# A change to a kernel

A Trainium2 kernel in raw Bass for eight cores. Each change is traced through the code before it is run; then its result is given, and at the end why.

## The inputs

From the reference program:

~~~python
D_MODEL = 2048
BATCH = 8
SEQ = 2048
DEPTH = 1
MIX_WIDTH = D_MODEL
POOL_WIDTH = D_MODEL // 2
POOL_WINDOWS = (2, 4, 8, 16)
POOL_GROUP = POOL_WIDTH // len(POOL_WINDOWS)
RET_WIDTH = MIX_WIDTH - POOL_WIDTH
RET_HEADS = 4
RET_HEAD_DIM = RET_WIDTH // RET_HEADS
RET_CHUNK = 128
ROPE_BASE = 10000.0
D_FF = -(-8 * D_MODEL // (3 * 256)) * 256
IN_WIDTH = POOL_WIDTH + 4 * RET_WIDTH
N_MOD = 6
EPS = 1e-6
kernel_name = 'hybrid_pool_retention_encoder_block'
def setup_inputs(seed: int = 0) -> dict:
    key = jax.random.key(seed)
    ks = jax.random.split(key, 20)
    f32 = jnp.float32
    L = DEPTH
    def nrm(k, shape, fan_in):
        return jax.random.normal(k, shape, f32) * (fan_in ** -0.5)
    base = np.log(-np.log(1.0 - 2.0 ** (-5.0 - np.arange(RET_HEADS)))).astype(np.float32)
    return {
        'x': jax.random.normal(ks[0], (BATCH, SEQ, D_MODEL), f32),
        'c': jax.random.normal(ks[1], (BATCH, D_MODEL), f32),
        'w_ada': nrm(ks[2], (L, D_MODEL, N_MOD * D_MODEL), D_MODEL),
        'b_ada': 0.02 * jax.random.normal(ks[3], (L, N_MOD * D_MODEL), f32),
        'norm1_g': 1.0 + 0.02 * jax.random.normal(ks[4], (L, D_MODEL), f32),
        'w_in': nrm(ks[5], (L, D_MODEL, IN_WIDTH), D_MODEL),
        'pool_w': nrm(ks[6], (L, len(POOL_WINDOWS), POOL_GROUP, POOL_GROUP), POOL_GROUP),
        'pool_scale': 1.0 + 0.02 * jax.random.normal(ks[7], (L, POOL_WIDTH), f32),
        'ret_decay_fwd': jnp.asarray(base)[None, :] + 0.05 * jax.random.normal(ks[8], (L, RET_HEADS), f32),
        'ret_decay_bwd': jnp.asarray(base)[None, :] + 0.05 * jax.random.normal(ks[9], (L, RET_HEADS), f32),
        'w_out': nrm(ks[10], (L, MIX_WIDTH, D_MODEL), MIX_WIDTH),
        'norm2_g': 1.0 + 0.02 * jax.random.normal(ks[11], (L, D_MODEL), f32),
        'w_gate': nrm(ks[12], (L, D_MODEL, D_FF), D_MODEL),
        'w_up': nrm(ks[13], (L, D_MODEL, D_FF), D_MODEL),
        'w_down': nrm(ks[14], (L, D_FF, D_MODEL), D_FF),
        'final_g': 1.0 + 0.02 * jax.random.normal(ks[15], (D_MODEL,), f32),
    }
~~~

## The kernel

This version passes the check below. Parts that the changes do not touch are left out, as marked.

~~~python
import numpy as np
import concourse.bass as bass
import concourse.mybir as mybir
from concourse.bass_utils import run_bass_kernel_spmd
F32 = mybir.dt.float32
BF16 = mybir.dt.bfloat16
U8 = mybir.dt.uint8
ALU = mybir.AluOpType
AF = mybir.ActivationFunctionType
AX = mybir.AxisListType
S = 2048
D = 2048
KC = 16
DFF = 5632
NFC = 44
NCH = 16
NH = 4
DH = 256
EPS = 1e-6
NCORES = 8
NDS = 6
NJP = NFC // 2
LN16 = -2.772588722239781
class Tally:
    def __init__(self, nc):
        self.nc = nc
        self.handle = {}
        self.count = {}
        self.value = {}
        self.final = False
    def sem(self, name):
        if name not in self.handle:
            self.handle[name] = self.nc.alloc_semaphore(name)
        return self.handle[name]
    def done(self, name, *event, by=1):
        h = self.sem(name)
        self.count[name] = self.count.get(name, 0) + by
        if event:
            if self.final:
                assert self.value[event] == (name, self.count[name]), event
            else:
                assert event not in self.value, event
                self.value[event] = (name, self.count[name])
        return h, by
    def landed(self, name, *event):
        return self.done(name, *event, by=16)
    def at(self, *event):
        if not self.final:
            return None, 1
        name, v = self.value[event]
        return self.handle[name], v
class Waits:
    def __init__(self, e):
        self.e = e
        self.top = {}
    def wait_ge(self, sem, v):
        if self.top.get(id(sem), 0) < v:
            self.top[id(sem)] = v
            self.e.wait_ge(sem, v)
class Count:
    def wait_ge(self, *a, **k):
        return self
    then_inc = matmul = transpose = activation = tensor_copy = tensor_tensor = tensor_scalar = wait_ge
    scalar_tensor_tensor = reciprocal = reduce_sum = memset = dma_start = wait_ge
class Arena:
    def __init__(self, nc, nbytes):
        self.t = nc.alloc_sbuf_tensor("arena", [128, nbytes], U8)
        self.n = nbytes
        self.off = 0
    def take(self, n):
        o = self.off
        self.off += (n + 63) // 64 * 64
        assert self.off <= self.n, f"SBUF arena overflow {self.off}>{self.n}"
        return o
    def at(self, off, shape, dtype, parts=128):
        esz = 2 if dtype == BF16 else 4
        ne = int(np.prod(shape))
        assert off + ne * esz <= self.n
        ap = self.t[0:parts, off:off + ne * esz].bitcast(dtype)
        if len(shape) == 2:
            ap = ap.rearrange("p (a b) -> p a b", b=shape[1])
        elif len(shape) == 3:
            ap = ap.rearrange("p (a b c) -> p a b c", b=shape[1], c=shape[2])
        return ap
    def alloc(self, shape, dtype, parts=128):
        esz = 2 if dtype == BF16 else 4
        return self.at(self.take(int(np.prod(shape)) * esz), shape, dtype, parts)
def v256(ap):
    return ap.rearrange("p (a b) -> p a b", b=256)
def v512(ap):
    return ap.rearrange("p (a b) -> p a b", b=512)
WIN_ORDER = [("p", 3), ("p", 2), ("p", 1), ("p", 0)] + [(c, h) for h in range(NH) for c in ("k", "v", "q", "g")]
WIN_BASE = {"p": 0, "q": 1024, "k": 2048, "v": 3072, "g": 4096}
WIN_SLOT = ["W0", "W1", "A0", "W1", "A0", "W0", "W1", "A0", "W0", "W1", "A0", "W0", "W1", "A0", "W0", "W1", "A0", "W0", "W1", "A0"]
SHIFT_SLOT = ["W2", "A1", "KVa", "KVb", "W2", "A1", "KVa", "W2"]
LANES = [(v, col) for v in (3, 4, 2) for col in range(KC)]
WO_ORDER = (0, 1, 3, 2, 4, 5, 6, 7)
GU_SEQ = [(0, 0), (0, 2), (0, 3), (1, 0), (1, 2), (1, 3), (0, 1), (1, 1)] + [(jp, tt) for jp in range(2, NJP) for tt in range(4)]
class Plan:
    def __init__(self):
        self.steps = []
        self.freed = {b: None for b in range(8)}
        self.ngrp = 0
        self.grp_of = {}
        self.v_grp = {}
        self.g_grp = {}
        self.rope_of = {}
        self.s32_of = {}
        self.slab_end = {}
        self.tile_end = {}
        self.late = []
        self.kdt_used = {}
        self.cast_of = {}
        self.ns32 = 0
        self.nrope = 0
        self.ncs = 0
        self.nlane = 0
        self.nada = 0
        self.nwin = 0
        self.nstg = 0
        self.stat_used = {}
        self.nstat = 0
        self.opening()
        self.pools()
        self.heads()
        self.outproj()
        self.gateup()
        self.down()
    def add(self, *step):
        self.steps.append(step)
    def bank(self, b, *emptied_by):
        prior, self.freed[b] = self.freed[b], emptied_by
        return prior
    def stat(self, *used_by):
        s_ = self.nstat % 16
        self.nstat += 1
        prior, self.stat_used[s_] = self.stat_used.get(s_), used_by
        return s_, prior
    def grp(self, key, tile):
        g = self.ngrp
        self.ngrp += 1
        self.slab_end[key] = ("grp", g)
        self.tile_end[tile] = ("grp", g)
        return g, g % 3, self.bank(g % 3, "ev", g)
    def mod_slab(self, v, cb, bank):
        self.add("mod", v, cb, bank, self.bank(bank, "modT", v) if cb == 0 else None)
    def ada_load(self):
        if self.nada < 8:
            self.add("adaload", self.nada)
            self.nada += 1
    def lane_load(self):
        if self.nlane < len(LANES):
            self.add("laneload", self.nlane)
            self.nlane += 1
    def mod_jobs(self):
        for cb in range(8):
            self.mod_slab(0, cb, 3)
            if cb != 3:
                self.ada_load()
            yield
        for i in range(len(LANES)):
            self.add("laneA", i)
            yield
            self.add("laneB", i)
            self.lane_load()
            yield
    def mod_step(self):
        if self.nmod < 8 + 2 * len(LANES):
            next(self.jobs)
            self.nmod += 1
    def xload(self, m):
        self.add("xload", m)
    def norm(self, m):
        self.add("nrm", m, *self.stat("xn", m))
    def xtr(self, m):
        if m < NCH:
            self.add("xtr", m, self.bank(4, "hT", m, 0), self.bank(5, "hT", m, 1))
    def norm_ahead(self, m):
        if m < NCH:
            self.norm(m)
            if m + 4 < NCH:
                self.xload(m + 4)
    def prefetch(self, upto):
        while self.nwin < min(upto, len(WIN_ORDER)):
            self.add("winload", self.nwin)
            self.nwin += 1
    def pool_group(self, gi, fc, tt):
        g, b, fr = self.grp(("p", gi), tt)
        self.grp_of["p", gi, fc, tt] = g
        self.add("pgrp", gi, fc, tt, g, b, fr)
    def pool_win(self, gi, fc):
        for part in range(max(1, gi) if gi != 1 else 2):
            self.add("pwin", gi, fc, part)
            yield
    def pool_lin(self, gi):
        for tt in range(4):
            k = self.nstg
            self.nstg += 1
            bk = [4 + (2 * (k + 1) + dc) % 4 for dc in range(2)]
            self.add("plin", gi, tt, k, bk, [self.bank(bk[dc], "plev", gi, tt, dc) for dc in range(2)])
            yield
    def tables(self):
        self.add("tab0")
        for h in range(NH):
            for item in range(5):
                self.add("tab", h, item)
                yield
    def opening(self):
        self.add("init")
        for cb in range(8):
# ... lines 211 to 223 left out
        self.nmod = 0
# ... lines 225 to 230 left out
        after = {0: (4,), 1: (5,), 2: (6, 7)}
# ... lines 232 to 253 left out
    def pools(self):
        tabs = self.tables()
        self.prefetch(4)
        for _ in range(4):
            self.mod_step()
        def stream_a():
            yield from self.pool_win(3, 1)
            yield from self.pool_lin(3)
            self.add("pwload", 1)
            yield from self.pool_win(2, 0)
            yield from self.pool_win(2, 1)
            yield from self.pool_lin(2)
            self.add("pwload", 0)
        sa_ = stream_a()
        order = [(1, fc, tt) for fc in range(2) for tt in range(4)] + [(0, fc, tt) for tt in range(4) for fc in range(2)]
        for i, (gi, fc, tt) in enumerate(order):
            if i % 2 == 1 and self.nmod < 8:
                self.mod_step()
            if i == 3:
                self.add("cload")
            self.pool_group(gi, fc, tt)
            next(sa_, None)
            if tt % 2 == 0:
# ... lines 277 to 286 left out
        for _ in sa_:
# ... lines 288 to 290 left out
        self.pool_tile_end = dict(self.tile_end)
        for tt in range(4):
            self.add("shift", tt)
        self.add("cact")
        for _ in range(3):
            self.lane_load()
    def cs_load(self):
        if self.ncs < 8 * NH:
            self.add("csload", self.ncs)
        self.ncs += 1
    def rope(self, c, h):
        for tt in range(4):
            i = self.nrope
            self.nrope += 1
            self.rope_of[i] = (c, h, tt)
            self.add("ropeA", c, h, tt, i, *self.grp((c, h), tt))
            yield
            self.add("ropeB", c, h, tt, i, *self.grp((c, h), tt))
            self.cs_load()
            yield
    def vals(self, h):
        for n2 in range(NCH // 2):
            g = self.grp(("v", h), n2 // 2)
            self.v_grp[h, n2] = g[0]
            self.add("vgrp", h, n2, *g)
            yield
    def gates(self, h):
        for tt in range(4):
            for fc in range(2):
                g = self.grp(("g", h), tt)
                self.g_grp[h, tt] = g[0]
                self.add("ggrp", h, tt, fc, *g)
                yield
    def flush(self):
        while self.late:
            self.add(*self.late.pop(0))
    def k_tr(self, h, ns_, dirn):
        j = (ns_[0] // 2) % 2
        self.add("ktr", h, ns_, dirn, self.bank(7, "kdt", h, dirn, ns_[-1]), self.kdt_used.get(j))
        for n in ns_:
            self.cast_of[h, dirn, n, "kdt"] = ("kdt", h, dirn, ns_[-1])
    def k_delta(self, h, n, dirn, first, bank):
        i = self.ns32
        self.ns32 += 1
        self.s32_of[i] = (h, dirn, n)
        self.add("kdelta", h, n, dirn, first, bank, i, self.cast_of[h, dirn, n, "kdt"], self.bank(bank, "S", i))
        self.kdt_used[(n // 2) % 2] = ("kdmm", h, dirn, n)
        self.late.append(("kcast", h, n, dirn, i))
    def bchain(self, h):
        prev = None
        for pr in [(14, 15), (12, 13), (10, 11), (8, 9), (6, 7), (4, 5), (2, 3), (1,), None]:
            if prev is not None:
                for q_, n in enumerate(sorted(prev, reverse=True)):
                    self.k_delta(h, n, "b", n == NCH - 1, 6 - q_)
            if pr is not None:
                self.k_tr(h, pr, "b")
                prev = pr
            else:
                self.k_tr(h, (0, 1), "f")
            yield
# ... lines 351 to 367 left out
    def alternate(self, ga, gb, lead=0, on_first=None):
        for _ in range(lead):
            next(ga)
            yield
        live = [gb, ga] if lead else [ga, gb]
        while live:
            for g in list(live):
                for _ in range(2):
                    try:
                        next(g)
                    except StopIteration:
                        live.remove(g)
                        if on_first is not None and len(live) == 1:
                            on_first()
                        break
                    yield
    def produce(self, gen, cons, rate):
        acc = 0.0
        while True:
            self.flush()
            try:
                next(gen)
            except StopIteration:
                return
            self.rounds += 1
            if (self.nmod - 8) * 108 < (self.rounds - 17) * 96:
                self.mod_step()
            acc += rate
            while acc >= 1.0:
                acc -= 1.0
                next(cons, None)
    def heads(self):
        def stream_b():
            for gi in (1, 0):
                yield from self.pool_win(gi, 0)
                yield from self.pool_win(gi, 1)
                for _ in range(2):
                    yield
                yield from self.pool_lin(gi)
        def both(a, b):
            for g in (a, b):
                for _ in g:
                    yield
        self.rounds = 0
# ... lines 412 to 424 left out
            self.produce(self.alternate(self.rope("q", h), self.gates(h), 4, lambda p_=pos: self.prefetch(p_ + 6)),
                         both(self.bchain(h), self.ocons), 0.8125)
            pos += 4
        while self.nmod < 8 + 2 * len(LANES):
            self.mod_step()
        self.add("a2")
    def outproj(self):
        self.live = True
        def out_round():
            if not self.live:
                return
            self.flush()
            if next(self.ocons, "end") == "end":
                self.live = False
        for i in WO_ORDER:
            self.add("woload", i)
        self.add("ctload", 0)
        self.add("x1load", 0)
        self.add("ctload", 1)
        self.add("x1load", 1)
        self.add("bcast", 2, [(0, self.bank(0, "bc", 2, 0)), (1, self.bank(1, "bc", 2, 1)),
                              (0, self.bank(0, "bc", 2, 2)), (1, self.bank(1, "bc", 2, 3))])
        out_round()
        while self.qdone < 0:
            out_round()
        late = None
        k = 0
        direct = False
        self.direct = {}
        for m in range(NCH):
            for db in range(4):
                self.flush()
                self.add("wout", m, db, k, k % 3, self.bank(k % 3, "wo", m, db))
                k += 1
                if late is not None and db == 0:
                    self.add("n2late", m - 1, late)
                    late = None
                if m > 0 and db in (1, 3):
                    if db == 1:
                        direct = not self.live and m - 1 >= 8
                    self.norm2_b(m - 1, db // 2, 3, direct)
                elif self.live:
                    out_round()
                    if m + 1 < NCH:
                        while self.qdone < m + 1:
                            out_round()
            s_, prior = self.stat("xn2", m)
            self.add("n2", m, s_, prior)
            late = s_
            if m + 2 < NCH:
                self.add("x1load", m + 2)
            if m % 2 == 1 and m // 2 + 2 < 8:
                self.add("ctload", m // 2 + 2)
            if m in (13, 14):
                self.add("preload", m - 13)
            if m == 7:
                assert not self.live
                self.add("h2load", 0)
        self.add("h2load", 1)
        self.add("n2late", NCH - 1, late)
    def norm2_b(self, m, half, b, direct):
        self.direct[m] = direct
        self.add("n2tr", m, half, b, direct, self.bank(b, "h2e", m, half))
    def ring_load(self, kind, key):
        k = len(self.ring)
        self.ring.append(key)
        self.add("ringload", k, kind, key)
        return k
# ... lines 493 to 496 left out
        def lanes():
            for cb in range(8):
                k = self.ring_load("ada", ("ada5", cb))
                for t_ in range(2):
                    self.add("glane", 2 * cb + t_, k, t_)
                    self.ring_end[k] = ("modT", 5, 2 * cb + t_)
                    yield
# ... lines 504 to 568 left out
def build_nc():
    nc = bass.Bass("TRN2", target_bir_lowering=False)
    def din(name, shape, dt=F32):
        return nc.dram_tensor(name, shape, dt, kind="ExternalInput").ap()
    x = din("x", [S, D])
    cT = din("cT", [128, KC])
    crow = din("crow", [D])
    w_ada = din("w_ada", [48, 128, 4096])
    b_ada = din("b_ada", [128, 6 * KC])
# ... lines 578 to 592 left out
    out = nc.dram_tensor("out", [S, D], F32, kind="ExternalOutput").ap()
    catT = nc.dram_tensor("catT", [8, 128, KC - 2, 256], BF16).ap()
    wsc = nc.dram_tensor("wsc", [4 * NDS, 128, 4096], BF16).ap()
    x1d = nc.dram_tensor("x1d", [S, D], F32).ap()
    h2d = nc.dram_tensor("h2d", [NCH, 128, KC * 128], BF16).ap()
    actd = nc.dram_tensor("actd", [4, 128, NFC * 512], BF16).ap()
    ar = Arena(nc, 207 * 1024)
    PS = [nc.alloc_psum_tensor(f"ps{i}", [128, 512], F32) for i in range(8)]
    PSB = [p[:, :].bitcast(BF16) for p in PS]
# ... lines 602 to 610 left out
    cact = ar.alloc((KC,), BF16)
    bT = ar.alloc((6, KC), F32)
    modT = ar.alloc((6, KC), F32)
# ... lines 614 to 622 left out
    o_W = [ar.take(8192) for _ in range(3)]
    o_X = ar.take(16384)
    o_hT = ar.take(65536)
    o_KV0 = ar.take(16384)
    o_CS = ar.take(8192)
# ... lines 628 to 635 left out
    L = S + 16
    LB = (L * 4 + 63) // 64 * 64
# ... lines 638 to 643 left out
    slab = {n_: ar.at(o_, (4096,), BF16) for n_, o_ in slab_at.items()}
    SC1 = [ar.at(o_, (4096,), BF16) for o_ in o_up + [o_sa, o_sb, o_po, o_W[2]]]
    c_bc = ar.at(o_X + 12288, (D,), BF16)
    junk = c_bc
    xh = [ar.at(o_X + i * 4096, (D,), BF16) for i in range(3)]
    hT = [ar.at(o_hT + t * 16384, (KC, 512), BF16) for t in range(4)]
    xt = [ar.at(o_, (D,), F32) for o_ in (o_KV0, o_KV0 + 8192, o_CS, o_RT)]
    c_in = ar.at(o_KV0 + 8192, (D,), F32)
    upad = [ar.at(o_, (L,), F32) for o_ in o_up]
    sa, sb = ar.at(o_sa, (L,), F32), ar.at(o_sb, (L,), F32)
    pooledT = ar.at(o_po, (2, S), BF16)
    stg = [ar.at(o_stg + i * 2048, (2, 2, 256), BF16) for i in range(2)]
    pw = [ar.at(o_pw + i * 1024, (2, 256), BF16) for i in range(2)]
    lane = [ar.at(o_, (2048,), BF16) for o_ in (o_W[2], o_W[2] + 4096, o_X + 8192)]
    kT = [ar.at(o_, (2, S), BF16) for o_ in (o_KV0, o_KV1)]
    vtok = [ar.at(o_ + 8192, (NCH, DH), BF16) for o_ in (o_KV0, o_KV1)]
    csb = [ar.at(o_CS + i * 4096, (2, 512), F32) for i in range(2)]
# ... lines 661 to 673 left out
    rstg = [ar.at(o_MISC + 11776 + i * 1024, (2, 256), BF16) for i in range(3)]
    assert o_MISC + 11776 + 3072 <= o_KV1
    b1 = modT[:, 0, :]
    wo = [ar.at(o_, (4096,), BF16) for o_ in (o_W[0], o_W[2], o_W[1], o_KV0 + 8192, o_CS, o_hT, o_hT + 8192, o_hT + 16384)]
    o_x1 = o_hT + 3 * 8192
    x1 = [ar.at(o_x1 + i * 8192, (D,), F32) for i in range(3)]
    g1_bc = ar.at(o_hT + 6 * 8192, (D,), F32)
# ... lines 681 to 699 left out
    plan = Plan()
    T = Tally(nc)
    done, landed, at = T.done, T.landed, T.at
    g_last = plan.slab_end["g", NH - 1]
    def st(s_, i):
        return stat[:, 4 * s_ + i:4 * s_ + i + 1]
    def nslab(jg):
        return min(8, NFC - jg * 8)
    def gu_slab(which, ld):
        return v256(pre[which] if ld is None else wo[ld[which] % 5])
    def tensor(e):
        w = Waits(e)
        def group(key, g, b, fr, fc, tt):
            if fr:
                w.wait_ge(*at(*fr))
            w.wait_ge(*at("win", *key))
            sl = v256(slab[WIN_SLOT[WIN_ORDER.index(key)]])
            for kc in range(KC):
                ins = e.matmul(PS[b][:, :], lhsT=sl[:, kc, fc * 128:(fc + 1) * 128], rhs=hT[tt][:, kc, :],
                               start=(kc == 0), stop=(kc == KC - 1))
            ins.then_inc(*done("pe", "grp", g))
        def shifted(tt):
            w.wait_ge(*at("sh", tt, 14))
            w.wait_ge(*at("sh", tt, 15))
        for kind, *a in plan.steps:
            if kind == "mod":
                v, cb, b, fr = a
                w.wait_ge(*at("cact1"))
                w.wait_ge(*at("ada", v, cb))
                if fr:
                    w.wait_ge(*at(*fr))
                sl = v256(SC1[cb] if v == 1 else slab[SHIFT_SLOT[cb]])
                for i in range(2):
                    for kc in range(KC):
                        ins = e.matmul(PS[b][:, 2 * cb + i:2 * cb + i + 1], lhsT=sl[:, kc, i * 128:(i + 1) * 128], rhs=cact[:, kc:kc + 1],
                                       start=(kc == 0), stop=(kc == KC - 1))
                ins.then_inc(*done("pe", "modmm", v, cb))
            elif kind == "xtr":
                m, *frs = a
# ... lines 739 to 815 left out
            elif kind == "outmm":
# ... lines 817 to 829 left out
                for i, (l_, r_) in enumerate(terms):
                    ins = e.matmul(PS[5][:, 0:256], lhsT=l_, rhs=r_, start=(i == 0), stop=(i == len(terms) - 1))
                ins.then_inc(*done("pe", "omm", h, n))
            elif kind == "outtr":
                h, n, fr = a
# ... lines 835 to 839 left out
                ins.then_inc(*done("pe", "otr", h, n))
            elif kind == "bcast":
                v, banks = a
                w.wait_ge(*at("modT", v, KC - 1))
                for q_, (b, fr) in enumerate(banks):
                    w.wait_ge(*at(*fr))
                    for i in range(4):
# ... lines 847 to 850 left out
            elif kind == "wout":
                m, db, k, b, fr = a
                mo = (m % 2) * 128
                w.wait_ge(*at("wo", db * 2))
                w.wait_ge(*at("wo", db * 2 + 1))
                w.wait_ge(*at("ct", m // 2))
                w.wait_ge(*at("ot", NH - 1, m))
                w.wait_ge(*at(*fr))
                for kc in range(KC):
# ... lines 860 to 915 left out
    def scalar(e):
        w = Waits(e)
        for kind, *a in plan.steps:
# ... lines 919 to 953 left out
            elif kind == "tab0":
                w.wait_ge(*at("dec"))
                e.activation(out=lg, in_=dec_sb, func=AF.Exp).then_inc(*done("act", "lg0"))
                w.wait_ge(*at("lg"))
                e.activation(out=cdec, in_=lg, func=AF.Exp, scale=128.0).then_inc(*done("act", "cdec"))
            elif kind == "tab":
                h, item = a
# ... lines 961 to 966 left out
                else:
                    o, i_ = kd[:, 4 * (item - 3) + h:4 * (item - 3) + h + 1], tm[:, 0:1]
                e.activation(out=o, in_=i_, func=AF.Exp).then_inc(*done("act", "tab", h, item))
            elif kind == "cact":
                w.wait_ge(*at("cin"))
                w.wait_ge(*at("modmm", 0, 7))
                e.activation(out=c_bc, in_=c_in, func=AF.Silu).then_inc(*done("act", "cbc"))
            elif kind == "shift":
                t, = a
                w.wait_ge(*at("modT", 0))
                w.wait_ge(*at(*plan.pool_tile_end[t]))
                for kc in range(2, KC, 3):
                    e.activation(out=hT[t][:, kc, :], in_=hT[t][:, kc, :], func=AF.Identity, bias=b1[:, kc:kc + 1]).then_inc(*done("act", "sh", t, kc))
            elif kind == "vgrp":
                h, n2, g, b, _ = a
                w.wait_ge(*at("grp", g))
                if h >= 2:
                    w.wait_ge(*at("omm", h - 2, NCH - 1))
                elif h == 0:
                    w.wait_ge(*at("cbc"))
                e.activation(out=vtok[h % 2][:, n2 * 2:n2 * 2 + 2, :], in_=PS[b][:, :].rearrange("p (a b) -> p a b", b=256),
                             func=AF.Copy).then_inc(*done("act", "ev", g))
            elif kind == "ggrp":
                h, tt, fc, g, b, _ = a
# ... lines 991 to 993 left out
                else:
                    w.wait_ge(*at("ot", h - 1, NCH - 1))
                e.activation(out=sgT[:, fc, tt * 512:(tt + 1) * 512], in_=PS[b][:, :], func=AF.Silu).then_inc(*done("act", "ev", g))
            elif kind == "ktr":
                h, ns_, dirn, _, used = a
                w.wait_ge(*at("ktr", h, dirn, ns_[-1]))
                w.wait_ge(*at("tab", NH - 1, 4))
                w.wait_ge(*at("pooled", 1, 1))
                if used:
# ... lines 1003 to 1022 left out
            elif kind == "outmm":
# ... lines 1024 to 1032 left out
                w.wait_ge(*at("oss", h, n))
                e.activation(out=st(s_, 1), in_=st(s_, 0), func=AF.Sqrt, scale=1.0 / DH, bias=epsb).then_inc(*done("act", "osd", h, n))
            elif kind == "outnorm":
                h, n, s_ = a
                w.wait_ge(*at("ors", h, n))
                e.activation(out=retn[n % 2], in_=PS[5][:, 0:256], func=AF.Copy, scale=st(s_, 2)).then_inc(*done("act", "retn", h, n))
            elif kind == "bcast":
                v, banks = a
                w.wait_ge(*at(*g_last))
                for q_, (b, _) in enumerate(banks):
                    w.wait_ge(*at("bcmm", v, q_))
                    e.activation(out=g1_bc[:, q_ * 512:(q_ + 1) * 512], in_=PS[b][:, :], func=AF.Copy).then_inc(*done("act", "bc", v, q_))
            elif kind == "n2":
                m, s_, prior = a
                w.wait_ge(*at("x1f", m, 3))
                if prior:
                    w.wait_ge(*at(*prior))
                w.wait_ge(*at("modT", *LANES[-1]))
                e.activation(out=junk, in_=x1[m % 3], func=AF.Square, accum_out=st(s_, 0)).then_inc(*done("act", "n2ss", m))
                w.wait_ge(*at("n2ss", m))
                e.activation(out=st(s_, 1), in_=st(s_, 0), func=AF.Sqrt, scale=1.0 / D, bias=epsb).then_inc(*done("act", "n2sd", m))
            elif kind == "n2tr":
                m, half, b, direct, _ = a
                if half == 0:
                    w.wait_ge(*at("a2"))
                    w.wait_ge(*at("n2tr", m, 0))
                    if direct:
                        w.wait_ge(*at("ot", NH - 1, NCH - 1))
                    elif m > 0:
                        w.wait_ge(*at("h2st", m - 1))
# ... lines 1063 to 1069 left out
            elif kind == "cact4":
                w.wait_ge(*at("cin4"))
                e.activation(out=c_bc, in_=c_in4, func=AF.Silu).then_inc(*done("act", "cbc4"))
            elif kind == "gu":
                q_, jp, tt, ld, sl = a
# ... lines 1075 to 1093 left out
    def vector(e):
        w = Waits(e)
        def lane_half(fl, i, half):
            sl = slice(half * 1024, half * 1024 + 1024)
            return e.scalar_tensor_tensor(out=fl[:, sl], in0=fl[:, sl], scalar=1.0, in1=c_bc[:, sl], op0=ALU.mult, op1=ALU.mult,
                                          accum_out=macc[:, i % 2, half:half + 1])
        def lane_sum(v, col, i):
            return e.scalar_tensor_tensor(out=modT[:, v, col:col + 1], in0=macc[:, i % 2, 0:1], scalar=macc[:, i % 2, 1:2],
                                          in1=bT[:, v, col:col + 1], op0=ALU.add, op1=ALU.add)
        def pool_part(gi, fc, part):
# ... lines 1104 to 1120 left out
            if part == (0, 1, 1, 2)[gi]:
# ... lines 1122 to 1128 left out
                for sd, c0 in ((0, 8), (1, S)):
                    ev = etmp[:, sd * 8:sd * 8 + 8]
                    e.tensor_tensor(out=ev, in0=cu[:, c0:c0 + 8], in1=edge_sb[:, gi, sd, :], op=ALU.mult).then_inc(*done("dve", "edged", gi, fc, sd))
                    w.wait_ge(*at("edged", gi, fc, sd))
                    e.tensor_tensor(out=po[:, c0 - 8:c0], in0=ev, in1=up[:, c0:c0 + 8],
                                    op=ALU.subtract).then_inc(*(done("dve", "pooled", gi, fc) if sd else done("dve")))
        for kind, *a in plan.steps:
# ... lines 1136 to 1139 left out
            elif kind == "mod":
                v, cb, b, _ = a
                if cb == 7:
                    w.wait_ge(*at("modmm", v, 7))
                    w.wait_ge(*at("bias"))
                    e.tensor_tensor(out=modT[:, v, :], in0=PS[b][:, 0:KC], in1=bT[:, v, :], op=ALU.add).then_inc(*done("dve", "modT", v))
            elif kind == "nrm":
                m, s_, _ = a
                w.wait_ge(*at("xsd", m))
# ... lines 1149 to 1202 left out
            elif kind == "shift":
                t, = a
                w.wait_ge(*at("modT", 0))
                w.wait_ge(*at(*plan.pool_tile_end[t]))
                for kc in range(KC):
                    if kc % 3 != 2:
                        e.tensor_scalar(out=hT[t][:, kc, :], in0=hT[t][:, kc, :], scalar1=b1[:, kc:kc + 1], scalar2=None,
                                        op0=ALU.add).then_inc(*done("dve", "sh", t, kc))
            elif kind == "laneA":
                i, = a
                w.wait_ge(*at("cbc"))
                w.wait_ge(*at("lane", i))
                if i >= 2:
                    w.wait_ge(*at("modT", *LANES[i - 2]))
                lane_half(lane[i % 3], i, 0).then_inc(*done("dve", "lane0", i))
            elif kind == "laneB":
                i, = a
                lane_half(lane[i % 3], i, 1).then_inc(*done("dve", "lane1", i))
                w.wait_ge(*at("lane1", i))
                lane_sum(*LANES[i], i).then_inc(*done("dve", "modT", *LANES[i]))
            elif kind == "ropeA":
                c, h, tt, i, g, b, _ = a
                w.wait_ge(*at("grp", g))
                w.wait_ge(*at("cs", i))
                if i == 0:
                    w.wait_ge(*at("tab", NH - 1, 4))
                else:
                    w.wait_ge(*at("roped", *plan.rope_of[i - 1]))
                e.tensor_tensor(out=rt[0], in0=PS[b][:, :], in1=csb[i % 2][:, 0, :], op=ALU.mult).then_inc(*done("dve"))
                e.tensor_tensor(out=rt[1], in0=PS[b][:, :], in1=csb[i % 2][:, 1, :], op=ALU.mult).then_inc(*done("dve", "ev", g))
# ... lines 1233 to 1280 left out
            elif kind == "outtr":
                h, n, _ = a
                ns = slice(n * 128, (n + 1) * 128)
                w.wait_ge(*at("otr", h, n))
                w.wait_ge(*at("ev", plan.g_grp[h, n // 4]))
                r4 = (n // 2) % 3
                if h == NH - 1:
# ... lines 1288 to 1296 left out
                e.tensor_tensor(out=dst, in0=PSB[3][:, 0:256].rearrange("p (a b) -> p a b", b=128), in1=sgT[:, :, ns],
                                op=ALU.mult).then_inc(*done("dve", "ot", h, n))
            elif kind == "a2":
                w.wait_ge(*at("modT", 4, KC - 1))
                w.wait_ge(*at("g2n"))
                e.scalar_tensor_tensor(out=a2, in0=modT[:, 4, :], scalar=1.0, in1=g2n_sb, op0=ALU.add, op1=ALU.mult).then_inc(*done("dve", "a2"))
            elif kind == "wout":
                m, db, k, b, _ = a
# ... lines 1305 to 1308 left out
                if k >= 2:
                    w.wait_ge(*at("x1f", (k - 2) // 4, (k - 2) % 4))
                e.tensor_tensor(out=tmpA[k % 2], in0=PS[b][:, :], in1=g1_bc[:, ds_], op=ALU.mult).then_inc(*done("dve", "wo", m, db))
                w.wait_ge(*at("wo", m, db))
                e.tensor_tensor(out=x1[m % 3][:, ds_], in0=x1[m % 3][:, ds_], in1=tmpA[k % 2], op=ALU.add).then_inc(*done("dve", "x1f", m, db))
            elif kind == "n2late":
# ... lines 1315 to 1388 left out
    def gpsimd(e):
        w = Waits(e)
        for kind, *a in plan.steps:
# ... lines 1392 to 1394 left out
            elif kind == "adaload":
                cb, = a
                n_ = SHIFT_SLOT[cb]
                if cb in (0, 4, 7):
                    w.wait_ge(*at("modmm", 1, 7) if cb == 0 else at("modmm", 0, 0 if cb == 4 else 4))
                elif cb == 1:
                    w.wait_ge(*at("xT", 14, 1))
                    w.wait_ge(*at("xsd", 15))
                elif cb == 5:
                    w.wait_ge(*at("modmm", 0, 1))
                elif cb == 6:
                    w.wait_ge(*at("modmm", 0, 2))
                else:
                    w.wait_ge(*at("xn", 12 if cb == 2 else 13))
                e.dma_start(out=slab[n_], in_=w_ada[cb]).then_inc(*landed("d" + n_, "ada", 0, cb))
            elif kind == "laneload":
                i, = a
                v, col = LANES[i]
                if i >= 3:
                    w.wait_ge(*at("lane1", i - 3))
                else:
                    w.wait_ge(*at("modmm", 0, 7))
                e.dma_start(out=lane[i % 3], in_=w_ada[v * 8 + col // 2][:, (col % 2) * 2048:(col % 2) * 2048 + 2048]).then_inc(*landed(f"dln{i % 3}", "lane", i))
            elif kind == "winload":
                i, = a
                n_ = WIN_SLOT[i]
                same = [j for j in range(i) if WIN_SLOT[j] == n_]
                if same:
                    w.wait_ge(*at(*plan.slab_end[WIN_ORDER[same[-1]]]))
                elif n_ == "A0":
                    w.wait_ge(*at("xT", NCH - 1, 1))
                c, h = WIN_ORDER[i]
                e.dma_start(out=slab[n_], in_=w_in[(WIN_BASE[c] + h * 256) // 256]).then_inc(*landed("d" + n_, "win", c, h))
            elif kind == "pwload":
                gi, = a
                if gi < 2:
                    w.wait_ge(*at("plmm", gi + 2, 3, 1))
                e.dma_start(out=pw[gi % 2], in_=pool_w[gi].rearrange("(cc p) d -> p cc d", p=128)).then_inc(*landed(f"dpw{gi % 2}", "pw", gi))
            elif kind == "woload":
                i, = a
                if i in (0, 2):
                    w.wait_ge(*at(*plan.slab_end["v" if i == 0 else "q", NH - 1]))
                elif i == 1:
                    w.wait_ge(*at("modT", *LANES[-1]))
                elif i == 3:
                    w.wait_ge(*at("omm", 2, NCH - 1))
                elif i == 4:
                    w.wait_ge(*at("roped", "q", NH - 1, 3))
                else:
                    w.wait_ge(*at(*g_last))
                e.dma_start(out=wo[i], in_=w_out[i]).then_inc(*landed(f"dwo{i}", "wo", i))
            elif kind == "preload":
                i, = a
# ... lines 1448 to 1483 left out
    def sync(e):
        w = Waits(e)
        for kind, *a in plan.steps:
# ... lines 1487 to 1509 left out
                for th in range(2):
                    ins = e.dma_start(out=catT[2 * tt + th][:, gi * 2:gi * 2 + 2, :], in_=stg[k % 2][:, th])
                    ins.then_inc(*(landed(f"dstg{k % 2}", "pst", k) if th else landed(f"dstg{k % 2}")))
            elif kind == "cload":
                w.wait_ge(*at("modmm", 0, 3))
                e.dma_start(out=c_in, in_=crow.partition_broadcast(128)).then_inc(*landed("dcin", "cin"))
            elif kind == "csload":
                i, = a
                if i < 2:
                    w.wait_ge(*at("tabin", NH - 1, 4))
                else:
                    w.wait_ge(*at("roped", *plan.rope_of[i - 2]))
                e.dma_start(out=csb[i % 2].rearrange("p a b -> p (a b)"), in_=cs[i % 4]).then_inc(*landed(f"dcs{i % 2}", "cs", i))
            elif kind == "outtr":
# ... lines 1524 to 1616 left out
        def _(e):
            tensor(e)
        @blk.scalar
        def _(e):
            scalar(e)
        @blk.vector
        def _(e):
            vector(e)
        @blk.gpsimd
        def _(e):
            gpsimd(e)
        @blk.sync
        def _(e):
            sync(e)
# ... lines 1631 to 1654 left out
    return cs, cm, edge.reshape(128, 64), np.eye(128, dtype=np.float32)
_NC_CACHE = {}
def kernel(x, c, w_ada, b_ada, norm1_g, w_in, pool_w, pool_scale, ret_decay_fwd, ret_decay_bwd,
# ... lines 1658 to 1661 left out
    pp = lambda v: np.ascontiguousarray(v.reshape(-1, 128).T)
    tiles = lambda w, n: np.ascontiguousarray(w.reshape(KC, 128, -1, n).transpose(2, 1, 0, 3)).reshape(-1, 128, KC * n)
    wo = f(w_out)[0].reshape(2, 8, 128, 4, 512).transpose(3, 0, 2, 1, 4)
    wd = f(w_down)[0].reshape(NFC, 128, 4, 512).transpose(2, 1, 0, 3)
    wa = f(w_ada)[0]
    lanes = wa[:, 4096:].reshape(D, 32, 2, 128).transpose(1, 3, 2, 0).reshape(32, 128, 4096)
    shared = {
        "w_ada": np.concatenate([tiles(np.ascontiguousarray(wa[:, :4096]), 256), lanes], axis=0), "b_ada": pp(f(b_ada)[0]),
        "g1n": pp(f(norm1_g)[0]), "g2n": pp(f(norm2_g)[0]), "fg": f(final_g),
        "w_in": tiles(f(w_in)[0], 256), "pool_w": f(pool_w)[0], "pscale": pp(f(pool_scale)[0]),
        "decay": np.ascontiguousarray(np.broadcast_to(
# ... lines 1673 to 1691 left out
~~~

## The check

Each version is built for the chip and then run in the instruction-level simulator with its race detector on. The run must end, and the outputs must be finite and agree with the reference within bounds. A version can fail by a data race, a semaphore race, a deadlock, NaN or inf, wrong values, a read of memory that it has not written, or a refusal by the build. The simulator fills memory that was never written with NaN and refuses most reads of bytes that still belong to an earlier tile.

## Change 1, to the kernel above

~~~diff
--- before.py
+++ after.py
@@ -93,8 +93,8 @@
 WIN_BASE = {"p": 0, "q": 1024, "k": 2048, "v": 3072, "g": 4096}
 WIN_SLOT = ["W0", "W1", "A0", "W1", "A0", "W0", "W1", "A0", "W0", "W1", "A0", "W0", "W1", "A0", "W0", "W1", "A0", "W0", "W1", "A0"]
 SHIFT_SLOT = ["W2", "A1", "KVa", "KVb", "W2", "A1", "KVa", "W2"]
-LANES = [(v, col) for v in (3, 4, 2) for col in range(KC)]
-WO_ORDER = (0, 1, 3, 2, 4, 5, 6, 7)
+MODS = [(v, cb) for v in (3, 4, 2) for cb in range(8)]
+MOD_SLOT = ["W2", "A1"]
 GU_SEQ = [(0, 0), (0, 2), (0, 3), (1, 0), (1, 2), (1, 3), (0, 1), (1, 1)] + [(jp, tt) for jp in range(2, NJP) for tt in range(4)]
 class Plan:
     def __init__(self):
@@ -114,7 +114,7 @@
         self.ns32 = 0
         self.nrope = 0
         self.ncs = 0
-        self.nlane = 0
+        self.nslab = 0
         self.nada = 0
         self.nwin = 0
         self.nstg = 0
@@ -148,24 +148,22 @@
         if self.nada < 8:
             self.add("adaload", self.nada)
             self.nada += 1
-    def lane_load(self):
-        if self.nlane < len(LANES):
-            self.add("laneload", self.nlane)
-            self.nlane += 1
+    def slab_load(self):
+        if self.nslab < len(MODS):
+            self.add("modload", self.nslab)
+            self.nslab += 1
     def mod_jobs(self):
         for cb in range(8):
             self.mod_slab(0, cb, 3)
             if cb != 3:
                 self.ada_load()
             yield
-        for i in range(len(LANES)):
-            self.add("laneA", i)
-            yield
-            self.add("laneB", i)
-            self.lane_load()
+        for v, cb in MODS:
+            self.add("mod", v, cb, 3, None)
+            self.slab_load()
             yield
     def mod_step(self):
-        if self.nmod < 8 + 2 * len(LANES):
+        if self.nmod < 8 + len(MODS):
             next(self.jobs)
             self.nmod += 1
     def xload(self, m):
@@ -269,8 +267,6 @@
         for i, (gi, fc, tt) in enumerate(order):
             if i % 2 == 1 and self.nmod < 8:
                 self.mod_step()
-            if i == 3:
-                self.add("cload")
             self.pool_group(gi, fc, tt)
             next(sa_, None)
             if tt % 2 == 0:
@@ -291,9 +287,8 @@
         self.pool_tile_end = dict(self.tile_end)
         for tt in range(4):
             self.add("shift", tt)
-        self.add("cact")
-        for _ in range(3):
-            self.lane_load()
+        for _ in range(2):
+            self.slab_load()
     def cs_load(self):
         if self.ncs < 8 * NH:
             self.add("csload", self.ncs)
@@ -390,7 +385,7 @@
             except StopIteration:
                 return
             self.rounds += 1
-            if (self.nmod - 8) * 108 < (self.rounds - 17) * 96:
+            if (self.nmod - 8) * 88 < (self.rounds - 17) * 24:
                 self.mod_step()
             acc += rate
             while acc >= 1.0:
@@ -425,7 +420,7 @@
             self.produce(self.alternate(self.rope("q", h), self.gates(h), 4, lambda p_=pos: self.prefetch(p_ + 6)),
                          both(self.bchain(h), self.ocons), 0.8125)
             pos += 4
-        while self.nmod < 8 + 2 * len(LANES):
+        while self.nmod < 8 + len(MODS):
             self.mod_step()
         self.add("a2")
     def outproj(self):
@@ -436,7 +431,7 @@
             self.flush()
             if next(self.ocons, "end") == "end":
                 self.live = False
-        for i in WO_ORDER:
+        for i in range(8):
             self.add("woload", i)
         self.add("ctload", 0)
         self.add("x1load", 0)
@@ -648,13 +643,11 @@
     xh = [ar.at(o_X + i * 4096, (D,), BF16) for i in range(3)]
     hT = [ar.at(o_hT + t * 16384, (KC, 512), BF16) for t in range(4)]
     xt = [ar.at(o_, (D,), F32) for o_ in (o_KV0, o_KV0 + 8192, o_CS, o_RT)]
-    c_in = ar.at(o_KV0 + 8192, (D,), F32)
     upad = [ar.at(o_, (L,), F32) for o_ in o_up]
     sa, sb = ar.at(o_sa, (L,), F32), ar.at(o_sb, (L,), F32)
     pooledT = ar.at(o_po, (2, S), BF16)
     stg = [ar.at(o_stg + i * 2048, (2, 2, 256), BF16) for i in range(2)]
     pw = [ar.at(o_pw + i * 1024, (2, 256), BF16) for i in range(2)]
-    lane = [ar.at(o_, (2048,), BF16) for o_ in (o_W[2], o_W[2] + 4096, o_X + 8192)]
     kT = [ar.at(o_, (2, S), BF16) for o_ in (o_KV0, o_KV1)]
     vtok = [ar.at(o_ + 8192, (NCH, DH), BF16) for o_ in (o_KV0, o_KV1)]
     csb = [ar.at(o_CS + i * 4096, (2, 512), F32) for i in range(2)]
@@ -674,7 +667,7 @@
     rstg = [ar.at(o_MISC + 11776 + i * 1024, (2, 256), BF16) for i in range(3)]
     assert o_MISC + 11776 + 3072 <= o_KV1
     b1 = modT[:, 0, :]
-    wo = [ar.at(o_, (4096,), BF16) for o_ in (o_W[0], o_W[2], o_W[1], o_KV0 + 8192, o_CS, o_hT, o_hT + 8192, o_hT + 16384)]
+    wo = [ar.at(o_, (4096,), BF16) for o_ in (o_KV0 + 8192, o_W[0], o_W[2], o_W[1], o_CS, o_hT, o_hT + 8192, o_hT + 16384)]
     o_x1 = o_hT + 3 * 8192
     x1 = [ar.at(o_x1 + i * 8192, (D,), F32) for i in range(3)]
     g1_bc = ar.at(o_hT + 6 * 8192, (D,), F32)
@@ -728,10 +721,11 @@
                 w.wait_ge(*at("ada", v, cb))
                 if fr:
                     w.wait_ge(*at(*fr))
-                sl = v256(SC1[cb] if v == 1 else slab[SHIFT_SLOT[cb]])
+                sl = v256(SC1[cb] if v == 1 else slab[SHIFT_SLOT[cb] if v == 0 else MOD_SLOT[cb % 2]])
                 for i in range(2):
+                    col = (256 + 16 * v if v > 1 else 0) + 2 * cb + i
                     for kc in range(KC):
-                        ins = e.matmul(PS[b][:, 2 * cb + i:2 * cb + i + 1], lhsT=sl[:, kc, i * 128:(i + 1) * 128], rhs=cact[:, kc:kc + 1],
+                        ins = e.matmul(PS[b][:, col:col + 1], lhsT=sl[:, kc, i * 128:(i + 1) * 128], rhs=cact[:, kc:kc + 1],
                                        start=(kc == 0), stop=(kc == KC - 1))
                 ins.then_inc(*done("pe", "modmm", v, cb))
             elif kind == "xtr":
@@ -840,7 +834,10 @@
                 ins.then_inc(*done("pe", "otr", h, n))
             elif kind == "bcast":
                 v, banks = a
-                w.wait_ge(*at("modT", v, KC - 1))
+                if v == 2:
+                    w.wait_ge(*at("modT", 2))
+                else:
+                    w.wait_ge(*at("modT", 5, KC - 1))
                 for q_, (b, fr) in enumerate(banks):
                     w.wait_ge(*at(*fr))
                     for i in range(4):
@@ -967,10 +964,6 @@
                 else:
                     o, i_ = kd[:, 4 * (item - 3) + h:4 * (item - 3) + h + 1], tm[:, 0:1]
                 e.activation(out=o, in_=i_, func=AF.Exp).then_inc(*done("act", "tab", h, item))
-            elif kind == "cact":
-                w.wait_ge(*at("cin"))
-                w.wait_ge(*at("modmm", 0, 7))
-                e.activation(out=c_bc, in_=c_in, func=AF.Silu).then_inc(*done("act", "cbc"))
             elif kind == "shift":
                 t, = a
                 w.wait_ge(*at("modT", 0))
@@ -982,8 +975,6 @@
                 w.wait_ge(*at("grp", g))
                 if h >= 2:
                     w.wait_ge(*at("omm", h - 2, NCH - 1))
-                elif h == 0:
-                    w.wait_ge(*at("cbc"))
                 e.activation(out=vtok[h % 2][:, n2 * 2:n2 * 2 + 2, :], in_=PS[b][:, :].rearrange("p (a b) -> p a b", b=256),
                              func=AF.Copy).then_inc(*done("act", "ev", g))
             elif kind == "ggrp":
@@ -1047,7 +1038,7 @@
                 w.wait_ge(*at("x1f", m, 3))
                 if prior:
                     w.wait_ge(*at(*prior))
-                w.wait_ge(*at("modT", *LANES[-1]))
+                w.wait_ge(*at("modmm", *MODS[-1]))
                 e.activation(out=junk, in_=x1[m % 3], func=AF.Square, accum_out=st(s_, 0)).then_inc(*done("act", "n2ss", m))
                 w.wait_ge(*at("n2ss", m))
                 e.activation(out=st(s_, 1), in_=st(s_, 0), func=AF.Sqrt, scale=1.0 / D, bias=epsb).then_inc(*done("act", "n2sd", m))
@@ -1055,6 +1046,7 @@
                 m, half, b, direct, _ = a
                 if half == 0:
                     w.wait_ge(*at("a2"))
+                    w.wait_ge(*at("modmm", *MODS[-1]))
                     w.wait_ge(*at("n2tr", m, 0))
                     if direct:
                         w.wait_ge(*at("ot", NH - 1, NCH - 1))
@@ -1142,7 +1134,8 @@
                 if cb == 7:
                     w.wait_ge(*at("modmm", v, 7))
                     w.wait_ge(*at("bias"))
-                    e.tensor_tensor(out=modT[:, v, :], in0=PS[b][:, 0:KC], in1=bT[:, v, :], op=ALU.add).then_inc(*done("dve", "modT", v))
+                    c0 = 256 + 16 * v if v > 1 else 0
+                    e.tensor_tensor(out=modT[:, v, :], in0=PS[b][:, c0:c0 + KC], in1=bT[:, v, :], op=ALU.add).then_inc(*done("dve", "modT", v))
             elif kind == "nrm":
                 m, s_, _ = a
                 w.wait_ge(*at("xsd", m))
@@ -1208,18 +1201,6 @@
                     if kc % 3 != 2:
                         e.tensor_scalar(out=hT[t][:, kc, :], in0=hT[t][:, kc, :], scalar1=b1[:, kc:kc + 1], scalar2=None,
                                         op0=ALU.add).then_inc(*done("dve", "sh", t, kc))
-            elif kind == "laneA":
-                i, = a
-                w.wait_ge(*at("cbc"))
-                w.wait_ge(*at("lane", i))
-                if i >= 2:
-                    w.wait_ge(*at("modT", *LANES[i - 2]))
-                lane_half(lane[i % 3], i, 0).then_inc(*done("dve", "lane0", i))
-            elif kind == "laneB":
-                i, = a
-                lane_half(lane[i % 3], i, 1).then_inc(*done("dve", "lane1", i))
-                w.wait_ge(*at("lane1", i))
-                lane_sum(*LANES[i], i).then_inc(*done("dve", "modT", *LANES[i]))
             elif kind == "ropeA":
                 c, h, tt, i, g, b, _ = a
                 w.wait_ge(*at("grp", g))
@@ -1297,7 +1278,7 @@
                 e.tensor_tensor(out=dst, in0=PSB[3][:, 0:256].rearrange("p (a b) -> p a b", b=128), in1=sgT[:, :, ns],
                                 op=ALU.mult).then_inc(*done("dve", "ot", h, n))
             elif kind == "a2":
-                w.wait_ge(*at("modT", 4, KC - 1))
+                w.wait_ge(*at("modT", 4))
                 w.wait_ge(*at("g2n"))
                 e.scalar_tensor_tensor(out=a2, in0=modT[:, 4, :], scalar=1.0, in1=g2n_sb, op0=ALU.add, op1=ALU.mult).then_inc(*done("dve", "a2"))
             elif kind == "wout":
@@ -1407,14 +1388,14 @@
                 else:
                     w.wait_ge(*at("xn", 12 if cb == 2 else 13))
                 e.dma_start(out=slab[n_], in_=w_ada[cb]).then_inc(*landed("d" + n_, "ada", 0, cb))
-            elif kind == "laneload":
+            elif kind == "modload":
                 i, = a
-                v, col = LANES[i]
-                if i >= 3:
-                    w.wait_ge(*at("lane1", i - 3))
+                v, cb = MODS[i]
+                if i >= 2:
+                    w.wait_ge(*at("modmm", *MODS[i - 2]))
                 else:
                     w.wait_ge(*at("modmm", 0, 7))
-                e.dma_start(out=lane[i % 3], in_=w_ada[v * 8 + col // 2][:, (col % 2) * 2048:(col % 2) * 2048 + 2048]).then_inc(*landed(f"dln{i % 3}", "lane", i))
+                e.dma_start(out=slab[MOD_SLOT[i % 2]], in_=w_ada[v * 8 + cb]).then_inc(*landed("d" + MOD_SLOT[i % 2], "ada", v, cb))
             elif kind == "winload":
                 i, = a
                 n_ = WIN_SLOT[i]
@@ -1432,12 +1413,14 @@
                 e.dma_start(out=pw[gi % 2], in_=pool_w[gi].rearrange("(cc p) d -> p cc d", p=128)).then_inc(*landed(f"dpw{gi % 2}", "pw", gi))
             elif kind == "woload":
                 i, = a
-                if i in (0, 2):
-                    w.wait_ge(*at(*plan.slab_end["v" if i == 0 else "q", NH - 1]))
+                if i == 0:
+                    w.wait_ge(*at("omm", 2, NCH - 1))
                 elif i == 1:
-                    w.wait_ge(*at("modT", *LANES[-1]))
+                    w.wait_ge(*at(*plan.slab_end["v", NH - 1]))
+                elif i == 2:
+                    w.wait_ge(*at("modmm", *MODS[-2]))
                 elif i == 3:
-                    w.wait_ge(*at("omm", 2, NCH - 1))
+                    w.wait_ge(*at(*plan.slab_end["q", NH - 1]))
                 elif i == 4:
                     w.wait_ge(*at("roped", "q", NH - 1, 3))
                 else:
@@ -1510,9 +1493,6 @@
                 for th in range(2):
                     ins = e.dma_start(out=catT[2 * tt + th][:, gi * 2:gi * 2 + 2, :], in_=stg[k % 2][:, th])
                     ins.then_inc(*(landed(f"dstg{k % 2}", "pst", k) if th else landed(f"dstg{k % 2}")))
-            elif kind == "cload":
-                w.wait_ge(*at("modmm", 0, 3))
-                e.dma_start(out=c_in, in_=crow.partition_broadcast(128)).then_inc(*landed("dcin", "cin"))
             elif kind == "csload":
                 i, = a
                 if i < 2:
@@ -1664,9 +1644,9 @@
     wo = f(w_out)[0].reshape(2, 8, 128, 4, 512).transpose(3, 0, 2, 1, 4)
     wd = f(w_down)[0].reshape(NFC, 128, 4, 512).transpose(2, 1, 0, 3)
     wa = f(w_ada)[0]
-    lanes = wa[:, 4096:].reshape(D, 32, 2, 128).transpose(1, 3, 2, 0).reshape(32, 128, 4096)
+    lanes = wa[:, 10240:].reshape(D, 8, 2, 128).transpose(1, 3, 2, 0).reshape(8, 128, 4096)
     shared = {
-        "w_ada": np.concatenate([tiles(np.ascontiguousarray(wa[:, :4096]), 256), lanes], axis=0), "b_ada": pp(f(b_ada)[0]),
+        "w_ada": np.concatenate([tiles(np.ascontiguousarray(wa[:, :10240]), 256), lanes], axis=0), "b_ada": pp(f(b_ada)[0]),
         "g1n": pp(f(norm1_g)[0]), "g2n": pp(f(norm2_g)[0]), "fg": f(final_g),
         "w_in": tiles(f(w_in)[0], 256), "pool_w": f(pool_w)[0], "pscale": pp(f(pool_scale)[0]),
         "decay": np.ascontiguousarray(np.broadcast_to(
~~~

### Trace

1. The hunks, in order.
 - Constants: `LANES` and `WO_ORDER` go; `MODS` (24 pairs) and `MOD_SLOT = ["W2", "A1"]` arrive.
 - Plan: `lane_load` becomes `slab_load`; `mod_jobs` emits 24 `mod` steps on bank 3 with prior `None`; `mod_step` limits and the rate in `produce` change; `cload` and `cact` go; two `slab_load` calls replace three lane loads; wo loads run 0..7.
 - Buffers: `c_in` and `lane` go; `wo[0..3]` permuted over W0, W2, W1 and KV0+8192.
 - Tensor: slab choice, PSUM column `256 + 16 * v + 2 * cb + i`, bcast wait.
 - Scalar: `cact` and the `cbc` wait go; n2 and n2tr wait on `modmm`.
 - Vector: `c0` for the bias add; lane steps go; a2 waits on `("modT", 4)`.
 - GpSimd: `modload`, woload waits. Sync: `cload` goes.
 - Host: v = 2, 3, 4 packed as tiles and only v = 5 as lanes.

2. Host layout. `tiles(wa[:, :10240], 256)` gives 10240/256 = 40 entries, and the lanes `reshape(D, 8, 2, 128)` give 8, so 48 in all, matching `din("w_ada", [48, 128, 4096])`. `w_ada[v * 8 + cb]` for v=2, cb=0 is 16, column 4096; for v=4, cb=7 it is 39, column 9984. v=5 stays at 40..47, where it was before (16 + 24). Each tile is laid [p][kc][256], and `sl[:, kc, i*128:(i+1)*128]` reads exactly that. Column 2·cb+i of modT matches the 128-blocks of `pp(b_ada)`. Values agree.

3. Trip counts. `mod_jobs` yields 8 + 24 = 32, and `nmod < 8 + len(MODS)` stops at 32. The pools take four steps, then one at each odd i while nmod < 8, so modmm 0,7 is planned before the two `slab_load` calls. modload 0 and 1 come there; the mod at index i then emits modload i+2, until 23. Index 23 is loaded after index 21. No slab is used before its load is planned.

4. Slab slots. SHIFT_SLOT uses W2 at cb 0, 4, 7 and A1 at 1, 5. modload 0 and 1 wait for `("modmm", 0, 7)`, past all of them since one PE count covers earlier matmuls. modload 2 (W2) waits for modmm of MODS[0], which read W2; modload 3 for MODS[1]; modload 23 for MODS[21]. Every overwrite follows its reader. No WIN_SLOT entry names W2 or A1.

5. Semaphores dW2 and dA1 are now shared between `ada 0` and the mod loads. Could a wait be met by two transfers in flight? Each load into a slot after its first waits for a matmul that PE issued after it had waited for that slot's previous load to reach its full count. Hence one transfer per semaphore at a time. The keys ("ada", 3, 0) and so on repeat none of the printed ones.

6. Deadlock on the GpSimd queue. modload i+2 waits for modmm of MODS[i], planned immediately before it. That matmul needs ada i, loaded two places earlier, and PE steps before it need loads earlier in the plan. The wait points backward in plan order. The woload sequence asks for omm 2,15, slab end v3, modmm MODS[22], slab end q3, roped q3, g_last: all produced before outproj consumes the weights.

7. Buffers under A1. `slab_at` is left out. cb=1 waits on `xT 14,1` and `xsd 15`, which points to A1 covering xh[2] (o_X+8192) and `junk` (o_X+12288). What writes junk late? n2 does, after `w.wait_ge(*at("modmm", *MODS[-1]))`; MODS[23] is the last A1 reader. n2tr has the same wait. `c_bc` is written next by cact4, planned later on the same scalar queue. The old kernel kept live silu(c) in c_bc through the heads, so nothing else could write there in that interval.

8. Removed waits. vgrp at h=0 waited on `cbc` because c_in lay in KV0+8192, which is vtok[0]. With c_in gone, the older tenants are xt[1] and the shift slab KVb. ACT's `shift` waited for `("modT", 0)`, which follows modmm 0,7, so the slab readers are done. bcast 2 waits for `("modT", 2)`, a2 for `("modT", 4)`; the DVE `mod` step records both at cb 7. Order 3, 4, 2 puts v=2 last.

9. wo permutation. wo[0] at KV0+8192 overlaps vtok[0], last used by head 2: waits for omm 2,15. wo[1] at W0: WIN index 17 is (v,3) in W0, and it waits for that end. wo[2] at W2 waits for MODS[-2], index 22, the last even index. wo[3] at W1: index 18 is (q,3), waited for. The ring set `wo[ld % 5]` keeps the same five addresses; its loads are partly left out, so nothing is claimed there.

10. PSUM bank 3. Columns: v=2 gives 288..303, v=3 304..319, v=4 320..335. outtr occupies `PSB[3][:, 0:256]` in bf16, fp32 columns 0..127. No byte is shared. `c0:c0 + KC` reads the same columns the matmuls wrote.

11. Accumulation bits. The Trainium skill's PSUM page says `first_mm` clears bits, not data, over the bank's written quadrants, and that a second group opened inside another breaks it. Each column's 16 matmuls run back to back on PE, so no other start falls within a group; the outtr transposes fall between steps. Finished columns keep their data.

12. Overwrite by n2tr, which also uses bank 3. PE passes bcast 2, with its wait for modT 2, before any n2tr. The DVE count behind modT 2 includes the earlier reads of v=3 and v=4. Closed.

13. Can PE write bank 3 while DVE reads it? `mod` has prior `None`, so after outtr(h, n) the PE does not wait for `("ot", h, n)` before a mod, and the DVE read of modT 3 is not awaited by mod (4, 0) or by a later outtr. The PSUM page calls a same-bank access by two engines a collision, even at disjoint columns. The code gives no direct order. In `produce`, `next(gen)` puts a producer step, normally a projection group, between an outtr of the previous round and the mod, leaving the short DVE copy time to finish; a lagging DVE could still overlap. Bytes stay disjoint, so this is a fault only if the check judges whole banks or the two coincide in time. It remains open.

14. Rate. `(nmod-8)*88 < (rounds-17)*24` issues index 0 at round 18 and index 23 at (rounds-17) > 84.3, round 102. With 32 rounds per head, that is inside head 3. Before round 18, PE steps already relied on shifted tiles, so modT 0 has been read out of bank 3.

15. Weighing. Layout, loads, slot reuse, semaphores and removed waits all close. The riskiest new access is the mod matmul in bank 3 beside outtr; bytes are kept apart by `256 + 16 * v`, and the n2tr reuse is closed by `w.wait_ge(*at("modT", 2))`. The forecast is a pass, with a PSUM bank conflict as the main alternative.

Verdict before the run: it passes the check (chance of passing: 68 in 100).

### Result

The version failed with a data race.

~~~text
PsumBankConflict: PSUM bank conflict (core 0): DVE READ(ps3) and the earlier PE WRITE(ps3) both use PSUM bank 3, partitions 0-31, and nothing orders them: the earlier instruction is PE instruction #2210 and engine DVE is only synchronized with PE instructions through #2190.
Prior Instruction I-2428 :  PE Matmult out=[dt.float32@ps3_set+312:[[512, 128], [1, 1]]] in=[dt.bfloat16@arena_set+611:[[105984, 128], [1, 1]], dt.bfloat16@arena_set+10464:[[105984, 128], [1, 128]]] start_tensor_calc=False stop_tensor_calc=False tile_size=(128, 128) tile_position=(0, 0) 
Current Instruction I-19506 : DVE TensorTensor out=[dt.bfloat16@arena_set+79072:[[105984, 128], [256, 2], [1, 128]]] in=[dt.bfloat16@ps3_set:[[1024, 128], [1, 256]], dt.bfloat16@arena_set+88800:[[105984, 128], [2048, 2], [1, 128]]] op=AluOpType.mult  update:S[dve]++1
~~~

## Trying a fix

Step 13 found this. Column 312 is v=3, cb=4, i=0: PE #2210 under prior `None`, while outtr's DVE read of `PSB[3]` knows PE only through #2190. Each mod must await bank 3's last reader, and later users must await `modT`; `mod_jobs` can supply both.

~~~diff
--- before.py
+++ after.py
@@ -160,5 +160,7 @@
             yield
         for v, cb in MODS:
-            self.add("mod", v, cb, 3, None)
+            self.add("mod", v, cb, 3, self.freed[3])
+            if cb == 7:
+                self.freed[3] = ("modT", v)
             self.slab_load()
             yield
~~~

Every late mod now waits for the recorded DVE reader of bank 3, and after cb 7 the next mod or outtr waits for `modT`. That orders both directions if outtr likely takes its prior through `self.bank`, in a left-out line. The new risk is a deadlock if an outtr read depends on a gate planned after the mod, or a hidden overlap in a left-out buffer. The waited events lie earlier in the plan, so a pass is favoured. Chance of passing: 83 in 100.

The patched version passed the check.

The run confirms that ordering each late `mod` behind bank 3's recorded user clears the conflict; the patched version was not run on a chip. The patch cures the fault and keeps the change. It gives up letting PE start a `mod` while DVE still reads that bank. The forecast guessed at a left-out line for the prior of `outtr`; the cure too rests on that line recording `("ot", h, n)` in `self.freed[3]`, and it is not printed. The `cb == 7` record was not tested alone, so its need is unproven.

## Why change 1 failed

The rule is bank and quadrant, in the check and on the Trainium skill's PSUM page; disjoint columns do not lift it. Before the change the v = 2, 3, 4 work ran on DVE from SBUF lanes, so PE had no such write to order.

A chip is exposed too: the skill page reports `PSUM_COLLISION`, wrong read data and status 1004 when such accesses coincide. Whether these two would coincide was not run.

The trace in hindsight. Step 13 found the exact pair and then left it open: "leaving the short DVE copy time to finish" replaced an ordering with a guess about duration. The message reports a pair that nothing orders, however far apart in time the two may fall. The `None` in the diff, against `if fr:`, already showed that the `mod` had no wait on the bank's reader. Step 15's "bytes are kept apart" therefore closed nothing.

Step 13's other half, `mod` (4, 0) against the unawaited `modT` 3 read, is also a pair that no wait of that `mod` orders; the message does not report it, and whether waits of PE steps in between order it is not shown. The patched version orders the next `mod` after that read through `self.freed[3] = ("modT", v)`, and likely the next `outtr`, whose plan line is left out.

Step 11's conclusion about finished columns concerns accumulation only, and step 14's rate only places the `mod` steps in the plan; it orders none of them against the DVE read.

To carry over. When matmuls are moved into a PSUM bank and quadrant that another engine also accesses, check that every one of them is ordered, directly or through other waits, after that engine's last access there and before its next; disjoint columns and likely timing do not order them.
